# A change to a kernel

A Trainium2 kernel in Tile for eight cores. Each change is traced through the code before it is run; then its result is given, and at the end why.

## The inputs

From the reference program:

~~~python
D_MODEL = 1024
BATCH = 1
SEQ = 1024
DEPTH = 2
CHUNK = 64
Q_BLOCK = 128
N_MIXERS = 2
BRANCH_WIDTH = D_MODEL
IN_WIDTH = 4 * BRANCH_WIDTH
SB_HEADS = 16
SB_HEAD_DIM = BRANCH_WIDTH // SB_HEADS
DIFF_HEADS = 8
DIFF_HEAD_DIM = BRANCH_WIDTH // (2 * DIFF_HEADS)
N_DIFF_LAYERS = DEPTH // N_MIXERS
ALIBI_MAX_EXP = 8.0
RMS_EPS = 1e-6
NEG_INF = -1e30
kernel_name = "hybrid_stickbreak_diffattn_adaln_trunk"
_drawn_inputs = setup_float32
def setup_float32(seed: int = 0) -> dict:
    key = jax.random.key(0)
    ks = jax.random.split(key, 12)
    d = D_MODEL
    f = jnp.float32
    x = jax.random.normal(ks[0], (BATCH, SEQ, d), f)
    c = jax.random.normal(ks[1], (BATCH, d), f)
    w_ada = jax.random.normal(ks[2], (DEPTH, d, 3 * d), f) * (0.5 * d ** -0.5)
    b_ada = jax.random.normal(ks[3], (DEPTH, 3 * d), f) * 0.01
    g_pre = 1.0 + 0.1 * jax.random.normal(ks[4], (DEPTH, d), f)
    g_post = 1.0 + 0.1 * jax.random.normal(ks[5], (DEPTH, d), f)
    w_in = jax.random.normal(ks[6], (DEPTH, d, IN_WIDTH), f) * d ** -0.5
    w_out = jax.random.normal(ks[7], (DEPTH, BRANCH_WIDTH, d), f) * BRANCH_WIDTH ** -0.5
    diff_lambda = 0.1 * jax.random.normal(ks[8], (N_DIFF_LAYERS, 4, DIFF_HEAD_DIM), f)
    diff_subln = 1.0 + 0.1 * jax.random.normal(ks[9], (N_DIFF_LAYERS, 2 * DIFF_HEAD_DIM), f)
    return {"x": x, "c": c, "w_ada": w_ada, "b_ada": b_ada, "g_pre": g_pre, "g_post": g_post,
            "w_in": w_in, "w_out": w_out, "diff_lambda": diff_lambda, "diff_subln": diff_subln}
def setup_float32(seed=0):
    import zlib
    import numpy as np
    out = dict(_drawn_inputs(seed))
    spreads = {}
    factors = {'b_ada': 3.234}
    for name, (base, spread) in spreads.items():
        noise = np.random.default_rng([zlib.crc32(name.encode()), seed]).standard_normal(out[name].shape)
        drawn = base * np.exp(spread * noise) if base else spread * noise
        out[name] = __import__('jax').numpy.asarray(drawn.astype(out[name].dtype))
    for name, factor in factors.items():
        out[name] = (out[name] * factor).astype(out[name].dtype)
    return out
def setup_inputs():
    return {k: jnp.asarray(v).astype(jnp.bfloat16) for k, v in setup_float32(0).items()}
~~~

## The kernel

This version passes the check below.

~~~python
import math
import ml_dtypes
import numpy as np
import concourse.bass as bass
import concourse.tile as tile
from concourse import mybir
ALL = ("core_a", "core_b", "hbm")
AF = mybir.ActivationFunctionType
OP = mybir.AluOpType
BF = mybir.dt.bfloat16
FH = mybir.dt.float16
F32 = mybir.dt.float32
GROUPS = [list(range(8))]
EPS = 1e-6
PIECES = ((0, 2), (2, 1), (3, 1))
LAM_INIT = 0.8 - 0.6 * math.exp(-0.3)
def input_shard_spec():
    return {
        "w_ada": (None, None, ALL),
        "b_ada": (None, ALL),
    }
def _constants(nc):
    eye = np.eye(128, dtype=np.float32)
    r = np.arange(128)
    strict = np.where(r[:, None] >= r[None, :], -1e30, 0.0).astype(np.float32)
    cb = np.concatenate([eye, strict, np.ones((128, 128), np.float32)], axis=1).astype(ml_dtypes.bfloat16)
    later = np.where(r[:, None] >= r[None, :], -8.0, 0.0)
    ch = np.concatenate([later, np.full((128, 128), -8.0)], axis=1).astype(np.float16)
    pair = (r[:, None] % 32 == r[None, :] % 32).astype(np.float32)
    cf = np.concatenate([eye, pair], axis=1)
    m = np.arange(1024)
    dist = np.abs(m[None, :] - 896 - r[:, None]).astype(np.float64)
    hidden = (m[None, :] >= 960) & (r[:, None] < 64)
    tab = np.stack([np.where(hidden, -1e30, -8.0 * 2.0 ** -(h + 1) * dist) for h in range(8)])
    tab = tab.reshape(1024, 1024).astype(np.float32)
    return (
        nc.inline_tensor(cb, "const_bf"),
        nc.inline_tensor(ch, "const_fh"),
        nc.inline_tensor(cf, "const_f32"),
        nc.inline_tensor(tab, "const_alibi"),
    )
def weave(a, b, na=1, nb=1):
    a, b = iter(a), iter(b)
    live = [True, True]
    while any(live):
        for t, (g, n) in enumerate(((a, na), (b, nb))):
            for _ in range(n):
                if live[t]:
                    try:
                        next(g)
                    except StopIteration:
                        live[t] = False
        yield
def chain(*gens):
    for g in gens:
        yield from g
def run(g):
    for _ in g:
        pass
def idle(n):
    for _ in range(n):
        yield
def kernel(tc, ins, outs):
    nc = tc.nc
    eng = mybir.EngineType
    from contextlib import ExitStack
    with ExitStack() as es:
        pools = (
            es.enter_context(tc.tile_pool(name="one", bufs=1)),
            es.enter_context(tc.tile_pool(name="wk", bufs=2)),
            es.enter_context(tc.tile_pool(name="wk3", bufs=5)),
            es.enter_context(tc.tile_pool(name="big", bufs=2, space=bass.MemoryType.PSUM)),
            es.enter_context(tc.tile_pool(name="sm", bufs=4, space=bass.MemoryType.PSUM)),
        )
        with tc.manual_schedule(engines={eng.SP}):
            _body(tc, nc, ins, outs, *pools)
def _body(tc, nc, ins, outs, one, wk, wk3, big_p, sm_p):
    eng = mybir.EngineType
    manual = tc.manual_schedule(engines={eng.PE, eng.Activation})
    manual.__enter__()
    out = outs[0]
    x, c = ins["x"], ins["c"]
    w_in, w_out = ins["w_in"], ins["w_out"]
    cbf_d, cfh_d, cf32_d, alibi_d = _constants(nc)
    def big(dt=F32, shape=(128, 2, 512)):
        return big_p.tile(list(shape), dt, tag="big", name="big")
    def sm(shape, dt=F32):
        return sm_p.tile(list(shape), dt, tag="sm", name="sm")
    SYNC = mybir.DependencyInfo(mybir.DependencyClass.Sync, mybir.DependencyReason.DATA)
    def after(ins_, dep):
        tc.add_manual_dep(ins_.ins, dep.ins.name, SYNC, reason="keep bulk loads behind the exchange")
    ld = nc.sync.dma_start
    nc.scalar.preload_act_table_set("natural_log_exp_and_others")
    c_sb = one.tile([128, 8], BF, name="c_sb")
    nc.scalar.dma_start(out=c_sb[:], in_=c[:, :].rearrange("o (p k) -> p (o k)", k=8))
    bada = one.tile([1, 2, 384], BF, name="bada")
    nc.scalar.dma_start(out=bada[:], in_=ins["b_ada"][:, :].unsqueeze(0))
    wada = [one.tile([128, 8, 384], BF, tag="wada", name="wada0"), None]
    for k in range(0, 8, 4):
        nc.scalar.dma_start(
            out=wada[0][:, k : k + 4, :], in_=ins["w_ada"][0].rearrange("(p k) c -> p k c", k=8)[:, k : k + 4, :]
        )
    pid = nc.sync.partition_id()
    xo = one.tile([128, 1024], BF, name="xo")
    ld(
        out=xo[:],
        in_=x[0].rearrange("(q r f) c -> q r f c", q=4, r=8)[:, bass.ds(pid, 1), :, :].rearrange("q r f c -> (q r) f c"),
    )
    vec = one.tile([32, 128], BF, name="vec")
    ld(out=vec[0:16, :], in_=ins["g_pre"][:, :].rearrange("l (c p) -> (l c) p", p=128))
    ld(out=vec[16:32, :], in_=ins["g_post"][:, :].rearrange("l (c p) -> (l c) p", p=128))
    cbf = one.tile([128, 384], BF, name="cbf")
    ld(out=cbf[:], in_=cbf_d[:, :])
    ident_t = one.tile([128, 128], BF, name="ident")
    nc.gpsimd.memset(ident_t[:], 1.0)
    nc.gpsimd.affine_select(
        out=ident_t[:],
        in_=ident_t[:],
        pattern=[[-1, 128]],
        compare_op=OP.is_equal,
        fill=0.0,
        base=0,
        channel_multiplier=1,
    )
    win = [one.tile([128, 8, 4, 128], BF, name=f"win{l}") for l in range(2)]
    def load_win(l, m):
        return ld(
            out=win[l][:, :, m, :],
            in_=w_in[l, :, bass.ds(pid * 128 + m * 1024, 128)].rearrange("(k p) c -> p k c", p=128),
        )
    win_k = load_win(0, 1)
    wout = [one.tile([128, 8, 1024], BF, name="wout0"), None]
    cfh = one.tile([128, 256], FH, name="cfh")
    cf32 = one.tile([128, 256], F32, name="cf32")
    alibi = one.tile([128, 1024], F32, name="alibi")
    lamv = one.tile([128, 4, 64], BF, name="lamv")
    gsub_c = one.tile([128, 1], BF, name="gsub_c")
    def load_wout1():
        wout[1] = one.tile([128, 8, 1024], BF, tag="hw", name="wout1")
        ld(out=wout[1][:], in_=w_out[1].rearrange("(k p) c -> p k c", p=128))
    ident, strict, ones = ident_t[:], cbf[:, 128:256], cbf[:, 256:384]
    later8, ones8 = cfh[:, 0:128], cfh[:, 128:256]
    ident_f, pair_f = cf32[:, 0:128], cf32[:, 128:256]
    eps = one.tile([128, 1], F32, name="eps")
    nc.gpsimd.memset(eps[:], EPS)
    one_bf = one.tile([1, 1], BF, name="one_bf")
    nc.gpsimd.memset(one_bf[:], 1.0)
    def sigmoid_to(dst, src, tmp):
        nc.scalar.activation(out=tmp, in_=src, func=AF.Exp, scale=-1.0)
        nc.vector.tensor_scalar(tmp, tmp, 1.0, 1e30, OP.add, OP.min)
        nc.vector.reciprocal(dst, tmp)
    ce = one.tile([128, 8], F32, name="ce")
    sigmoid_to(ce[:], c_sb[:], ce[:])
    cond = one.tile([128, 8], BF, name="cond")
    after(win_k, nc.vector.tensor_tensor(cond[:], ce[:], c_sb[:], OP.mult))
    gv = one.tile([128, 32], F32, name="gv")
    svec, shvec, gate = [None, None], [None, None], [None, None]
    def ada(l):
        acc = [sm([128, 1])[:] for _ in range(3)]
        for k in range(8):
            for t in range(3):
                nc.tensor.matmul(
                    acc[t], wada[l][:, k, t * 128 : (t + 1) * 128], cond[:, k : k + 1], start=k == 0, stop=False
                )
            if k == 3:
                yield
        for t in range(3):
            nc.tensor.matmul(acc[t], bada[0:1, l, t * 128 : (t + 1) * 128], one_bf[:], start=False, stop=True)
        mine = one.tile([128, 3], F32, name=f"adamine{l}")
        for t in range(3):
            ada.evac = nc.vector.tensor_copy(mine[:, t : t + 1], acc[t])
        ac = one.tile([128, 8, 3], F32, name=f"adac{l}")
        with tc.collective(replica_groups=GROUPS, shared_outs=[ac[:]], sems=1) as cc:
            inc = cc.remote_dma_broadcast_einops(ac[:], mine[:], remote_sem=cc.sems[0], repeat="R p t -> S p R t")
            cc.wait_inc(cc.sems[0], inc, acquire=[ac[:]])
        ada_all[l] = ac[:].rearrange("p r t -> p (r t)")
        yield
        if l:
            scale_vec(l)
    ada_all = [None, None]
    def scale_vec(l):
        flat = ada_all[l]
        s = one.tile([128, 8], F32, name=f"s{l}")
        nc.vector.scalar_tensor_tensor(s[:], flat[:, 8:16], 1.0, gv[:, l * 8 : l * 8 + 8], OP.add, OP.mult)
        svec[l], shvec[l] = s, flat[:, 0:8]
        g = one.tile([128, 8], F32, name=f"gg{l}")
        nc.vector.tensor_tensor(g[:], flat[:, 16:24], gv[:, 16 + l * 8 : 24 + l * 8], OP.mult)
        gate[l] = g
    def rstd_to(dst, src, scale, e=None):
        nc.scalar.activation(out=dst, in_=src, func=AF.Ln, scale=scale, bias=(e or eps)[:])
        nc.scalar.activation(out=dst, in_=dst, func=AF.Exp, scale=-0.5)
    def per_ch(v):
        return v.unsqueeze(2).broadcast_to([128, 8, 64])
    h0 = one.tile([128, 2, 8, 2, 8, 32], BF, name="h0T", tag="hw")
    hT = [[h0[:, h] for h in range(2)], [None] * 3]
    def send_rows(cc, sem, dst, src):
        inc = 0
        for q in range(dst.shape[2]):
            inc += cc.remote_dma_broadcast_einops(
                dst[:, :, q, :, :], src[:, :, q * 32 : q * 32 + 32], remote_sem=sem, repeat="R p c f -> S p c R f"
            )
        return inc
    def gather_rows(dst, src):
        with tc.collective(replica_groups=GROUPS, shared_outs=[dst], sems=1) as cc:
            inc = send_rows(cc, cc.sems[0], dst, src)
            cc.wait_inc(cc.sems[0], inc, acquire=[dst])
    xoT = one.tile([128, 8, 128], F32, name="xoT")
    junk0 = wk.tile([128, 1024], BF, tag="th", name="junk")
    ss0 = one.tile([128, 1], F32, name="ss0")
    rs0 = one.tile([128, 1], F32, name="rs0")
    nc.scalar.activation(out=junk0[:], in_=xo[:], func=AF.Square, accum_out=ss0[:])
    rstd_to(rs0[:], ss0[:], 1.0 / 1024)
    xn = one.tile([128, 1024], BF, name="xn")
    nc.vector.tensor_scalar(xn[:], xo[:], rs0[:], None, OP.mult)
    g = ada(0)
    next(g)
    next(g)
    pt = sm([128, 8, 128], BF)
    for k in range(8):
        nc.tensor.transpose(pt[:, k, :], xn[:, k * 128 : (k + 1) * 128], ident)
    pgv = sm([128, 32], BF)
    nc.tensor.transpose(pgv[:], vec[:], ident[0:32, 0:32])
    nc.vector.tensor_copy(gv[:], pgv[:])
    scale_vec(0)
    ptr = sm([128, 8, 128], BF)
    for k in range(8):
        nc.tensor.transpose(ptr[:, k, :], xo[:, k * 128 : (k + 1) * 128], ident)
    after(load_win(0, 0), ada.evac)
    hs0 = [one.tile([128, 8, 64], BF, name=f"hs0{h}") for h in range(2)]
    tm = wk.tile([128, 8, 64], F32, name="t")
    nc.vector.tensor_tensor(tm[:], pt[:, :, 0:64], per_ch(svec[0][:]), OP.mult)
    mod = nc.vector.tensor_tensor(hs0[0][:], tm[:], per_ch(shvec[0]), OP.add)
    for k in range(8):
        nc.scalar.activation(
            out=hs0[1][:, k, :],
            in_=pt[:, k, 64:128],
            func=AF.Identity,
            scale=svec[0][:, k : k + 1],
            bias=shvec[0][:, k : k + 1],
        )
    with tc.collective(replica_groups=GROUPS, shared_outs=hT[0], sems=2) as cc:
        incs = [send_rows(cc, cc.sems[h], hT[0][h], hs0[h][:]) for h in range(2)]
        for h in range(2):
            cc.wait_inc(cc.sems[h], incs[h], acquire=[hT[0][h]])
    after(load_win(0, 3), mod)
    load_win(0, 2)
    ld(out=cfh[:], in_=cfh_d[:, :])
    with tc.issue_after(mod.ins):
        nc.vector.tensor_copy(xoT[:], ptr[:])
    run(g)
    qT = [one.tile([128, 1024], BF, name=f"qT{l}") for l in range(2)]
    kT = [one.tile([128, 1024], BF, name=f"kT{l}") for l in range(2)]
    vv = [one.tile([128, 8, 128], BF, name=f"vv{l}") for l in range(2)]
    gz0 = [one.tile([128, 512], F32, name=f"gz0{h}") for h in range(2)]
    zboth = one.tile([128, 2, 512], F32, name="zc", tag="z")
    zc = [zboth[:, h] for h in range(2)]
    def bulk_loads():
        wada[1] = one.tile([128, 8, 384], BF, tag="wada", name="wada1")
        src1 = ins["w_ada"][1].rearrange("(p k) c -> p k c", k=8)
        after(ld(out=wada[1][:], in_=src1), inproj_qk.first)
        ld(out=wout[0][:], in_=w_out[0].rearrange("(k p) c -> p k c", p=128))
        for m in range(4):
            load_win(1, m)
        ld(out=cf32[:], in_=cf32_d[:, :])
        ld(out=alibi[:], in_=alibi_d[bass.ds(pid * 128, 128), :])
        ld(out=lamv[:], in_=ins["diff_lambda"][0].partition_broadcast(128))
        ld(out=gsub_c[:], in_=ins["diff_subln"][0].unsqueeze(1))
    def inproj_qk(l, h):
        r0, n = (PIECES[h][0] * 256, PIECES[h][1] * 256) if l else (h * 512, 512)
        cols = slice(r0, r0 + n)
        for m in (1, 0):
            ps = sm([128, n])
            for k in range(8):
                mm = nc.tensor.matmul(ps[:], win[l][:, k, m, :], hT[l][h][:, k, :, :, :], start=k == 0, stop=k == 7)
                inproj_qk.first = inproj_qk.first or mm
                if k % 2 == 1:
                    yield
            if m == 1:
                nc.scalar.copy(kT[l][:, cols], ps[:])
            else:
                nc.vector.tensor_copy(qT[l][:, cols], ps[:])
    inproj_qk.first = None
    def inproj0_vz(h):
        ps = sm([128, 512])
        for k in range(8):
            nc.tensor.matmul(ps[:], win[0][:, k, 3, :], hT[0][h][:, k, :, :, :], start=k == 0, stop=k == 7)
            if k % 2 == 1:
                yield
        nc.scalar.activation(out=gz0[h][:], in_=ps[:], func=AF.Softplus, scale=-1.0)
        nc.vector.tensor_copy(zc[h], ps[:])
        ps = sm([128, 4, 128])
        for i in range(4):
            for k in range(8):
                nc.tensor.matmul(
                    ps[:, i, :], hT[0][h][:, k, i // 2, 4 * (i % 2) : 4 * (i % 2) + 4, :], win[0][:, k, 2, :], start=k == 0, stop=k == 7
                )
            yield
        nc.vector.tensor_copy(vv[0][:, 4 * h : 4 * h + 4, :], ps[:])
    def gates0(h):
        nc.scalar.activation(out=gz0[h][:], in_=gz0[h][:], func=AF.Exp, scale=-1.0)
        nc.gpsimd.tensor_tensor(gz0[h][:], gz0[h][:], zc[h], OP.mult)
    class Stick:
        def __init__(self, h):
            self.h, self.q0, self.nj = h, 512 * h, 4 * (h + 1)
            self.off = [max(0, 128 * j - self.q0) for j in range(self.nj)] + [512]
            sp = one.tile([128, self.nj, 2, 512], FH, name=f"sp{h}", tag="spb" if h else "hf10")
            st = [one.tile([128, 2, 512], FH, name=f"st{h}{j}") for j in range(2)]
            if h:
                sh = one.tile([128, 4, 2, 512], FH, name="st1", tag="hf11")
                st += [sh[:, j] for j in range(4)]
            self.sp, self.st = [sp[:, j] for j in range(self.nj)], st
            self.after = [None] * self.nj
        def logits(self, ps, j, stop):
            off, q0 = self.off, self.q0
            diag = 128 * j >= q0
            for hd in range(2):
                pr = slice(hd * 64, hd * 64 + 64)
                nc.tensor.matmul(
                    ps[:, hd, off[j] : 512],
                    kT[0][pr, j * 128 : (j + 1) * 128],
                    qT[0][pr, q0 + off[j] : q0 + 512],
                    start=True,
                    stop=stop and not diag,
                )
            if diag:
                for hd in range(2):
                    nc.tensor.matmul(ps[:, hd, off[j] : off[j] + 128], ident, strict, start=False, stop=stop)
        def spread(self):
            off, sp, st, after, nj = self.off, self.sp, self.st, self.after, self.nj
            for j in reversed(range(nj)):
                ps = big()
                self.logits(ps, j, True)
                nc.scalar.activation(
                    out=sp[j][:, :, off[j] :], in_=ps[:, :, off[j] :], func=AF.Softplus, scale=0.125
                )
                if j == nj - 2:
                    after[j] = sp[j + 1]
                elif j < nj - 2:
                    a, b = off[j + 1], off[j + 2]
                    if b > a:
                        nc.vector.tensor_copy(st[j][:, :, a:b], sp[j + 1][:, :, a:b])
                    nc.vector.tensor_tensor(st[j][:, :, b:], sp[j + 1][:, :, b:], after[j + 1][:, :, b:], OP.add)
                    after[j] = st[j]
                yield
        def attend(self, pc, ahead=1):
            qa, nq = PIECES[pc]
            lo, n = qa * 256 - self.q0, nq * 256
            hi, per = lo + n, 512 // n
            off = [max(o, lo) for o in self.off]
            nj = sum(o < hi for o in off)
            pv = sm([128, n])
            def weights(js):
                ps = big(shape=(128, 2, per, n))
                for i, j in enumerate(js):
                    for hd in range(2):
                        pr = slice(hd * 64, hd * 64 + 64)
                        nc.tensor.matmul(
                            ps[:, hd, i, off[j] - lo :],
                            kT[0][pr, j * 128 : (j + 1) * 128],
                            qT[0][pr, self.q0 + off[j] : self.q0 + hi],
                            start=i == 0,
                            stop=False,
                        )
                w = wk3.tile([128, 2, per, n], BF, tag="e", name="w")
                end = [len(js) - 1, js[-1] == nj - 1]
                for i, j in enumerate(js):
                    a, last = off[j] - lo, j == nj - 1
                    for hd in range(2):
                        if 128 * j >= self.q0 + lo:
                            nc.tensor.matmul(ps[:, hd, i, a : a + 128], ident, strict, start=False, stop=False)
                    for hd in range(2):
                        nc.tensor.matmul(
                            ps[:, hd, i, a:], later8, self.sp[j][:, hd, off[j] : hi], start=False, stop=last
                        )
                    if not last:
                        for hd in range(2):
                            nc.tensor.matmul(
                                ps[:, hd, i, off[j + 1] - lo :],
                                ones8,
                                self.after[j][:, hd, off[j + 1] : hi],
                                start=False,
                                stop=end == [i, last],
                            )
                groups = [js] if all(off[j] == lo for j in js) else [[j] for j in js]
                for gr in groups:
                    i0, i1, a = gr[0] - js[0], gr[-1] - js[0] + 1, off[gr[0]] - lo
                    nc.scalar.activation(
                        out=w[:, :, i0:i1, a:], in_=ps[:, :, i0:i1, a:], func=AF.Exp, scale=0.125
                    )
                return w
            def values(js, w):
                for i, j in enumerate(js):
                    a = off[j] - lo
                    for hd in range(2):
                        nc.tensor.matmul(
                            pv[hd * 64 : hd * 64 + 64, a:],
                            vv[0][:, j, hd * 64 : hd * 64 + 64],
                            w[:, hd, i, a:],
                            start=j == 0,
                            stop=j == nj - 1,
                        )
            todo = []
            for j0 in range(0, nj, per):
                js = list(range(j0, min(j0 + per, nj)))
                todo.append((js, weights(js)))
                if len(todo) > ahead:
                    values(*todo.pop(0))
                yield
            while todo:
                values(*todo.pop(0))
                yield
            y = one.tile([128, n], BF, name=f"y0{pc}")
            nc.vector.tensor_tensor(y[:], pv[:], gz0[self.h][:, lo:hi], OP.mult)
            y0[pc] = y
    y0 = [None] * 3
    def exchange(y, name):
        n = y.shape[-1] // 256
        yr = one.tile([128, 8, n * 32], BF, name=name)
        with tc.collective(replica_groups=GROUPS, shared_outs=[yr[:]], sems=1, stream="a2a") as cc:
            inc = 0
            for q in range(n):
                inc += cc.remote_dma_broadcast_einops(
                    yr[:, :, q * 32 : q * 32 + 32],
                    y[:, q * 256 : q * 256 + 256],
                    remote_sem=cc.sems[0],
                    rearrange="R p (S f) -> S p R f",
                )
            cc.wait_inc(cc.sems[0], inc, acquire=[yr[:]])
        return yr
    x1 = [one.tile([128, 8, 32 * n], F32, name=f"x1{pc}") for pc, (_, n) in enumerate(PIECES)]
    def outproj0(pc, yr):
        qa, nq = PIECES[pc]
        w = nq * 32
        def per_c(v):
            return v.unsqueeze(2).broadcast_to([128, 8, w])
        ps = sm([128, 8, w])[:]
        for n in range(8):
            for k in range(8):
                nc.tensor.matmul(
                    ps[:, n, :], wout[0][:, k, n * 128 : (n + 1) * 128], yr[:, k, :], start=k == 0, stop=k == 7
                )
            if n % 4 == 3:
                yield
        rs = wk.tile([128, 64], F32, name="rs64")
        rs_b = rs[:, 0:w].unsqueeze(1).broadcast_to([128, 8, w])
        def square(src):
            sq = wk.tile([128, 8, 64], BF, name="sq")
            nc.scalar.activation(out=sq[:, :, 0:w], in_=src, func=AF.Square)
            return sq
        def total(sq):
            dst = sm([128, w])
            for k in range(8):
                nc.tensor.matmul(dst[:], ones, sq[:, k, 0:w], start=k == 0, stop=k == 7)
            rstd_to(rs[:, 0:w], dst[:], 1.0 / 1024)
        sq = square(ps)
        t = wk.tile([128, 8, 64], F32, name="t")
        gy = t[:, :, 0:w]
        nc.vector.tensor_tensor(gy, ps, per_c(gate[0][:]), OP.mult)
        yield
        total(sq)
        nc.vector.tensor_tensor(gy, gy, rs_b, OP.mult)
        nc.vector.tensor_tensor(x1[pc][:], gy, xoT[:, :, qa * 32 : qa * 32 + w], OP.add)
        sq = square(x1[pc][:])
        t = wk.tile([128, 8, 64], F32, name="t")
        xs = t[:, :, 0:w]
        nc.vector.tensor_tensor(xs, x1[pc][:], per_c(svec[1][:]), OP.mult)
        yield
        total(sq)
        nc.vector.tensor_tensor(xs, xs, rs_b, OP.mult)
        hs = wk.tile([128, 8, 64], BF, name="hs")
        nc.vector.tensor_tensor(hs[:, :, 0:w], xs, per_c(shvec[1]), OP.add)
        hT[1][pc] = one.tile([128, 8, nq, 8, 32], BF, name=f"h1T{pc}", **({"tag": "hf10"} if pc == 0 else {}))
        gather_rows(hT[1][pc][:], hs[:, :, 0:w])
    gsub = one.tile([128, 1], F32, name="gsub")
    neglam = one.tile([128, 1], F32, name="neglam")
    def lam_setup():
        nc.vector.tensor_scalar(gsub[:], gsub_c[:], 1.0 - LAM_INIT, None, OP.mult)
        d = one.tile([128, 2], F32, name="lamd")
        pr = one.tile([128, 2, 64], F32, name="lampr")
        for i in range(2):
            nc.vector.tensor_tensor_reduce(
                pr[:, i, :], lamv[:, 2 * i, :], lamv[:, 2 * i + 1, :], 1.0, 0.0, OP.mult, OP.add, d[:, i : i + 1]
            )
        e = one.tile([128, 2], F32, name="lame")
        nc.scalar.activation(out=e[:], in_=d[:], func=AF.Exp)
        nc.vector.scalar_tensor_tensor(neglam[:], e[:, 1:2], -LAM_INIT, e[:, 0:1], OP.add, OP.subtract)
    def inproj1_vz(pc):
        qa, nq = PIECES[pc]
        for q in range(nq):
            ps = sm([128, 2, 2, 128])
            for ii in range(2):
                for k in range(8):
                    nc.tensor.matmul(
                        ps[:, ii, :, :],
                        hT[1][pc][:, k, q, 4 * ii : 4 * ii + 4, :],
                        win[1][:, k, 2:4, :],
                        start=k == 0,
                        stop=k == 7,
                    )
                yield
            t0 = 2 * (qa + q)
            nc.vector.tensor_copy(vv[1][:, t0 : t0 + 2, :], ps[:, :, 0, :])
            nc.scalar.copy(gz1[:, t0 : t0 + 2, :], ps[:, :, 1, :])
    def gates1(pc):
        qa, nq = PIECES[pc]
        z = gz1[:, 2 * qa : 2 * (qa + nq), :]
        thb = wk.tile([128, 4, 128], F32, tag="th", name="th")
        th = thb[:, 0 : 2 * nq, :]
        nc.vector.tensor_scalar(th, z, -80.0, None, OP.max)
        nc.scalar.activation(out=th, in_=th, func=AF.Exp, scale=-1.0)
        nc.scalar.activation(out=th, in_=th, func=AF.Ln, bias=1.0)
        nc.scalar.activation(out=th, in_=th, func=AF.Exp, scale=-1.0)
        nc.vector.tensor_tensor(z, th, z, OP.mult)
    y1 = [one.tile([128, 256], BF, name=f"y1{t}") for t in range(4)]
    class Diff:
        def __init__(self, i):
            self.i, self.W = i, 128 * (i + 1)
        def probs(self):
            i, W = self.i, self.W
            if W <= 512:
                b = big()
                lp = [b[:, 0, :], b[:, 1, :]]
            else:
                lp = [big(shape=(128, 1024))[:] for _ in range(2)]
            for a in range(0, W, 512):
                for n in range(2):
                    pr = slice(n * 64, n * 64 + 64)
                    nc.tensor.matmul(
                        lp[n][:, a : min(a + 512, W)],
                        qT[1][pr, i * 128 : (i + 1) * 128],
                        kT[1][pr, a : min(a + 512, W)],
                        start=True,
                        stop=True,
                    )
            self.es = []
            sums = []
            for n in range(2):
                lg = wk.tile([128, 1024], F32, tag="lg", name="lg")
                mx = wk3.tile([128, 1], F32, tag="mx", name="mx")
                nc.vector.tensor_tensor_reduce(
                    lg[:, 0:W], lp[n][:, 0:W], alibi[:, 1024 - W :], -0.125, 3.0e38, OP.add, OP.min, mx[:]
                )
                e = wk3.tile([128, 1024], BF, tag="e", name="e")
                sm_ = wk3.tile([128, 1], F32, tag="sumx", name="sumx")
                nc.scalar.activation(
                    out=e[:, 0:W], in_=lg[:, 0:W], func=AF.Exp, scale=-1.0, bias=mx[:], accum_out=sm_[:]
                )
                self.es.append(e)
                sums.append(sm_)
            sl = wk3.tile([128, 1], F32, tag="sl", name="sl")
            nc.vector.tensor_tensor(sl[:], sums[0][:], neglam[:], OP.mult)
            self.eb = wk3.tile([128, 1], F32, tag="eb", name="eb")
            nc.vector.scalar_tensor_tensor(self.eb[:], sums[0][:], EPS, sums[0][:], OP.mult, OP.mult)
            rc = wk3.tile([128, 1], F32, tag="rc", name="rc")
            nc.vector.reciprocal(rc[:], sums[1][:])
            d = wk3.tile([128, 128], BF, tag="d", name="d")
            nc.vector.tensor_scalar(d[:], ident, rc[:], sl[:], OP.mult, OP.mult)
            self.ds = [ident, d[:]]
        def combine(self):
            i = self.i
            self.wt = wk3.tile([128, 8, 128], BF, tag="e", name="wt")
            for a in range(0, i + 1, 4):
                b = min(a + 4, i + 1)
                wp = sm([128, 4, 128])
                for k in range(a, b):
                    for n in range(2):
                        nc.tensor.matmul(
                            wp[:, k - a, :],
                            self.es[n][:, k * 128 : (k + 1) * 128],
                            self.ds[n],
                            start=n == 0,
                            stop=n == 1,
                        )
                if a:
                    nc.vector.tensor_copy(self.wt[:, a:b, :], wp[:, 0 : b - a, :])
                else:
                    nc.scalar.copy(self.wt[:, a:b, :], wp[:, 0 : b - a, :])
        def values(self):
            i = self.i
            po = sm([128, 128])
            for k in range(i + 1):
                nc.tensor.matmul(po[:], self.wt[:, k, :], vv[1][:, k, :], start=k == 0, stop=k == i)
            junk = wk.tile([128, 128], BF, name="junk1")
            rs = wk.tile([128, 1], F32, name="rs1")
            nc.scalar.activation(out=junk[:], in_=po[:], func=AF.Square, accum_out=rs[:])
            rstd_to(rs[:], rs[:], 1.0 / 128, self.eb)
            self.yy = wk.tile([128, 128], BF, name="yy")
            nc.vector.scalar_tensor_tensor(self.yy[:], po[:], rs[:], gz1[:, i, :], OP.mult, OP.mult)
        def turn(self):
            i = self.i
            pt = sm([128, 128], BF)
            nc.tensor.transpose(pt[:], self.yy[:], ident)
            nc.vector.tensor_scalar(
                y1[i // 2][:, (i % 2) * 128 : (i % 2 + 1) * 128], pt[:], gsub[:], None, OP.mult
            )
    def diff(tiles):
        n = len(tiles)
        ds = [Diff(i) for i in tiles]
        for s in range(n + 3):
            if s < n:
                ds[s].probs()
                yield
            if 0 <= s - 3 < n:
                ds[s - 3].turn()
            if 0 <= s - 2 < n:
                ds[s - 2].values()
                yield
            if 0 <= s - 1 < n:
                ds[s - 1].combine()
                yield
    ggrow = one.tile([128, 256], F32, name="ggrow")
    x1r = [one.tile([128, 256], BF, name=f"x1r{t}") for t in range(4)]
    def final_prep():
        gb = one.tile([128, 8, 32], BF, name="gb")
        nc.vector.tensor_copy(gb[:], gate[1][:].unsqueeze(2).broadcast_to([128, 8, 32]))
        pg = sm([128, 256])
        for n in range(8):
            p0 = (n // 2) * 32
            nc.tensor.matmul(
                pg[p0 : p0 + 32, (n % 2) * 128 : (n % 2 + 1) * 128],
                gb[:, n, :],
                ident,
                start=True,
                stop=True,
                tile_position=(0, p0),
            )
        nc.vector.tensor_copy(ggrow[:], pg[:])
    def rows_back(pc):
        qa, nq = PIECES[pc]
        xb = wk.tile([128, 8, 64], BF, name="xb")
        nc.vector.tensor_copy(xb[:, :, 0 : nq * 32], x1[pc][:])
        for q in range(nq):
            pt = sm([128, 256], BF)
            for n in range(8):
                p0 = (n // 2) * 32
                nc.tensor.transpose(
                    pt[p0 : p0 + 32, (n % 2) * 128 : (n % 2 + 1) * 128],
                    xb[:, n, q * 32 : q * 32 + 32],
                    ident,
                    tile_position=(0, p0),
                )
            nc.vector.tensor_copy(x1r[qa + q][:], pt[:])
    def outproj1(t, yr):
        ps = sm([128, 256])[:]
        for k in range(8):
            for cg in range(4):
                nc.tensor.matmul(
                    ps[cg * 32 : cg * 32 + 32, :],
                    yr[:, k, :],
                    wout[1][:, k, cg * 256 : (cg + 1) * 256],
                    start=k == 0,
                    stop=k == 7,
                    tile_position=(0, cg * 32),
                )
        yield
        junk = wk.tile([128, 256], BF, name="junk2")
        ss = wk.tile([128, 1], F32, name="ss2")
        nc.scalar.activation(out=junk[:], in_=ps, func=AF.Square, accum_out=ss[:])
        tt = wk.tile([128, 256], F32, tag="t", name="t2")
        nc.vector.tensor_tensor(tt[:], ps, ggrow[:], OP.mult)
        yield
        pss = sm([128, 1])
        nc.tensor.matmul(pss[:], pair_f, ss[:], start=True, stop=True)
        rs = wk.tile([128, 1], F32, name="rs2")
        rstd_to(rs[:], pss[:], 1.0 / 1024)
        yield
        fin = wk.tile([128, 256], BF, name="fin")
        nc.vector.scalar_tensor_tensor(fin[:], tt[:], rs[:], x1r[t][:], OP.mult, OP.add)
        fa = one.tile([128, 8, 256], BF, name=f"fa{t}", tag=f"fa{t % 2}")
        with tc.collective(replica_groups=GROUPS, shared_outs=[fa[:]], sems=1, stream="out") as cc:
            inc = cc.remote_dma_broadcast_einops(
                fa[:], fin[:], remote_sem=cc.sems[0], repeat="R p f -> S p R f"
            )
            cc.wait_inc(cc.sems[0], inc, acquire=[fa[:]])
        for cg in range(4):
            nc.sync.dma_start(
                out=out[0, t * 256 : (t + 1) * 256, cg * 256 : (cg + 1) * 256].rearrange("(R r) c -> r R c", r=32),
                in_=fa[cg * 32 : cg * 32 + 32, :, :],
            )
    A, B = Stick(0), Stick(1)
    run(inproj_qk(0, 0))
    bulk_loads()
    run(inproj0_vz(0))
    run(weave(A.spread(), inproj_qk(0, 1), 1, 2))
    run(weave(chain(idle(2), B.spread()), inproj0_vz(1)))
    load_wout1()
    nc.scalar.preload_act_table_set("natural_log_exp_and_others")
    gates0(0)
    run(weave(A.attend(0), ada(1)))
    yr = [None] * 3
    yr[0] = exchange(y0[0], "yr00")
    gates0(1)
    gz1 = one.tile([128, 8, 128], F32, name="gz1", tag="z")
    final_prep()
    def step(*gs, n=1):
        for _ in range(n):
            for g in gs:
                next(g, None)
    o0 = outproj0(0, yr[0])
    at = B.attend(1)
    step(at)
    step(o0, n=3)
    step(at)
    step(o0)
    run(at)
    yr[1] = exchange(y0[1], "yr01")
    run(o0)
    at = B.attend(2)
    step(at, n=2)
    o1 = outproj0(1, yr[1])
    step(o1, n=3)
    step(at)
    step(o1)
    run(at)
    yr[2] = exchange(y0[2], "yr02")
    run(o1)
    lam_setup()
    gq = inproj_qk(1, 0)
    step(gq, n=4)
    o2 = outproj0(2, yr[2])
    step(o2, n=3)
    run(gq)
    step(o2)
    D = [Diff(i) for i in range(8)]
    D[0].probs()
    gv_ = inproj1_vz(0)
    step(gv_)
    run(o2)
    D[1].probs()
    run(gv_)
    gates1(0)
    D[0].combine()
    D[2].probs()
    run(inproj_qk(1, 1))
    D[0].values()
    D[1].combine()
    D[3].probs()
    run(inproj1_vz(1))
    D[0].turn()
    D[1].values()
    D[2].combine()
    run(inproj_qk(1, 2))
    D[7].probs()
    D[1].turn()
    y1r = [None] * 4
    y1r[0] = exchange(y1[0], "yr10")
    D[2].values()
    D[3].combine()
    run(inproj1_vz(2))
    D[6].probs()
    D[2].turn()
    D[3].values()
    gates1(2)
    D[7].combine()
    rows_back(0)
    D[3].turn()
    y1r[1] = exchange(y1[1], "yr11")
    D[5].probs()
    D[7].values()
    D[6].combine()
    gates1(1)
    f = outproj1(0, y1r[0])
    step(f, n=2)
    D[7].turn()
    D[4].probs()
    D[6].values()
    run(f)
    rows_back(1)
    D[5].combine()
    D[6].turn()
    y1r[3] = exchange(y1[3], "yr13")
    f = outproj1(1, y1r[1])
    step(f, n=2)
    D[5].values()
    D[4].combine()
    run(f)
    rows_back(2)
    D[5].turn()
    D[4].values()
    f = outproj1(3, y1r[3])
    step(f, n=2)
    D[4].turn()
    y1r[2] = exchange(y1[2], "yr12")
    run(f)
    run(outproj1(2, y1r[2]))
    manual.__exit__(None, None, None)
~~~

## The check

Each version is built for the chip and then run in the instruction-level simulator with its race detector on. The run must end, and the outputs must be finite and agree with the reference within bounds. A version can fail by a data race, a semaphore race, a deadlock, NaN or inf, wrong values, a read of memory that it has not written, or a refusal by the build. The simulator fills memory that was never written with NaN and refuses most reads of bytes that still belong to an earlier tile. Tile gives a tile its slot at its first write; tiles of one tag take their slots in the order in which the code first writes them, while other ready work may be reordered; a deadlock over slots is found when the kernel is built.

## Change 1, to the kernel above

~~~diff
--- before.py
+++ after.py
@@ -501,16 +501,15 @@
             t0 = 2 * (qa + q)
             nc.vector.tensor_copy(vv[1][:, t0 : t0 + 2, :], ps[:, :, 0, :])
             nc.scalar.copy(gz1[:, t0 : t0 + 2, :], ps[:, :, 1, :])
-    def gates1(pc):
-        qa, nq = PIECES[pc]
-        z = gz1[:, 2 * qa : 2 * (qa + nq), :]
-        thb = wk.tile([128, 4, 128], F32, tag="th", name="th")
-        th = thb[:, 0 : 2 * nq, :]
-        nc.vector.tensor_scalar(th, z, -80.0, None, OP.max)
+    def gates1(q, eng):
+        z = gz1[:, 2 * q : 2 * q + 2, :]
+        thb = wk.tile([128, 2, 128], F32, tag="th", name="th")
+        th = thb[:]
+        eng.tensor_scalar(th, z, -80.0, None, OP.max)
         nc.scalar.activation(out=th, in_=th, func=AF.Exp, scale=-1.0)
         nc.scalar.activation(out=th, in_=th, func=AF.Ln, bias=1.0)
         nc.scalar.activation(out=th, in_=th, func=AF.Exp, scale=-1.0)
-        nc.vector.tensor_tensor(z, th, z, OP.mult)
+        eng.tensor_tensor(z, th, z, OP.mult)
     y1 = [one.tile([128, 256], BF, name=f"y1{t}") for t in range(4)]
     class Diff:
         def __init__(self, i):
@@ -710,77 +709,79 @@
     o1 = outproj0(1, yr[1])
     step(o1, n=3)
     step(at)
+    gq = inproj_qk(1, 0)
+    step(gq, n=4)
     step(o1)
+    run(gq)
+    D = [Diff(i) for i in range(8)]
+    D[0].probs()
+    step(at)
+    lam_setup()
     run(at)
     yr[2] = exchange(y0[2], "yr02")
     run(o1)
-    lam_setup()
-    gq = inproj_qk(1, 0)
-    step(gq, n=4)
+    D[1].probs()
+    gv_ = inproj1_vz(0)
+    step(gv_, n=3)
     o2 = outproj0(2, yr[2])
     step(o2, n=3)
-    run(gq)
+    D[0].combine()
+    gates1(0, nc.gpsimd)
+    D[2].probs()
+    run(gv_)
     step(o2)
-    D = [Diff(i) for i in range(8)]
-    D[0].probs()
-    gv_ = inproj1_vz(0)
-    step(gv_)
-    run(o2)
-    D[1].probs()
-    run(gv_)
-    gates1(0)
-    D[0].combine()
-    D[2].probs()
-    run(inproj_qk(1, 1))
-    D[0].values()
     D[1].combine()
     D[3].probs()
+    gq = inproj_qk(1, 1)
+    step(gq, n=4)
+    run(o2)
+    gates1(1, nc.gpsimd)
+    run(gq)
+    D[0].values()
+    D[2].combine()
+    D[5].probs()
     run(inproj1_vz(1))
+    gates1(2, nc.gpsimd)
     D[0].turn()
     D[1].values()
-    D[2].combine()
+    D[3].combine()
     run(inproj_qk(1, 2))
     D[7].probs()
     D[1].turn()
     y1r = [None] * 4
     y1r[0] = exchange(y1[0], "yr10")
     D[2].values()
-    D[3].combine()
+    D[5].combine()
     run(inproj1_vz(2))
-    D[6].probs()
     D[2].turn()
     D[3].values()
-    gates1(2)
+    D[6].probs()
+    gates1(3, nc.vector)
     D[7].combine()
     rows_back(0)
     D[3].turn()
     y1r[1] = exchange(y1[1], "yr11")
-    D[5].probs()
+    D[5].values()
+    D[4].probs()
     D[7].values()
     D[6].combine()
-    gates1(1)
     f = outproj1(0, y1r[0])
     step(f, n=2)
+    D[5].turn()
     D[7].turn()
-    D[4].probs()
+    run(f)
     D[6].values()
-    run(f)
+    D[4].combine()
     rows_back(1)
-    D[5].combine()
+    f = outproj1(1, y1r[1])
+    step(f, n=2)
     D[6].turn()
     y1r[3] = exchange(y1[3], "yr13")
-    f = outproj1(1, y1r[1])
-    step(f, n=2)
-    D[5].values()
-    D[4].combine()
     run(f)
     rows_back(2)
-    D[5].turn()
     D[4].values()
-    f = outproj1(3, y1r[3])
-    step(f, n=2)
     D[4].turn()
     y1r[2] = exchange(y1[2], "yr12")
-    run(f)
+    run(outproj1(3, y1r[3]))
     run(outproj1(2, y1r[2]))
     manual.__exit__(None, None, None)
~~~

### Trace

1. Hunks, in order.
 - `gates1(pc)` becomes `gates1(q, eng)`. The tile of tag `th` shrinks to `[128, 2, 128]`, the slice is `gz1[:, 2*q : 2*q+2, :]`, and its two elementwise ops run on the given engine.
 - The layer-1 `inproj_qk(1, 0)`, the list `D` and `D[0].probs()` move in front of the end of `B.attend(2)`. `lam_setup()` now follows `D[0].probs()` and one `step(at)`.
 - `D[1].probs()`, `inproj1_vz(0)`, `o2` and the combines are re-interleaved. `D[5].probs()` comes before `D[7]`.
 - The four `gates1` calls use quarters 0 to 3, three on `nc.gpsimd` and one on `nc.vector`.
 - The tail reorders `D[4..7]`, `rows_back` and `outproj1`. Touched: tag `e` (5 slots), `sm` (4 slots), `big` (2 slots), `neglam`, `gz1`, `kT[1]`, `qT[1]`, `vv[1]`.

2. `gates1` operands. `gz1` and `th` are SBUF tiles from `one` and `wk`. The Trainium skill states that GpSimd cannot reach PSUM; none is named here. The ops are `tensor_scalar` with max and `tensor_tensor` with mult in F32. Quarter q=0 takes rows 0:2 and q=3 takes rows 6:8, inside the 8 of `gz1`. The largest `th` tile is no bigger than before. The operands are in order.

3. Does each quarter of `gz1` exist before its gate?
 - `inproj1_vz(0)` has nq=2 and yields once per `ii`. After `step(gv_, n=3)`, q=0 has done both yields and both copies (rows 0:2), and q=1 has done `ii=0`. So `gates1(0, nc.gpsimd)` reads written rows.
 - `run(gv_)` writes rows 2:4 before `gates1(1, ...)`.
 - `inproj1_vz(1)` has qa=2, t0=4, and writes rows 4:6 before `gates1(2, ...)`.
 - `inproj1_vz(2)` writes rows 6:8 before `gates1(3, nc.vector)`.
 The consumers agree: `D[0].values()` and `D[1].values()` use rows 0 and 1, `D[2]` and `D[3]` use rows 2 and 3 after `gates1(1)`, and `D[5].values()` uses row 5 after `gates1(2)`. All are covered.

4. Does `inproj_qk(1, 0)` have its input when moved up? It reads `hT[1][0]`, which is assigned and gathered at the end of `outproj0(0, ...)`. `run(o0)` stands before `at = B.attend(2)`, so the tile exists. `step(gq, n=4)` runs the eight matmuls of m=1 up to the yield at k=7; `run(gq)` then copies `kT[1]` and produces `qT[1]` for columns 0:512. `D[0].probs()` has W=128 and reads columns 0:128 of both, after `run(gq)`.

5. Every read in `D[0].probs()` at its new place.
 - `alibi` is loaded in `bulk_loads()`.
 - `lp`, `lg`, `mx`, `e` and `sums` are made inside.
 - Next comes `nc.vector.tensor_tensor(sl[:], sums[0][:], neglam[:], OP.mult)`. Who writes `neglam`?
 - The declaration is `neglam = one.tile([128, 1], F32, name="neglam")`, with no memset. The only write is the last line of `lam_setup()`: `nc.vector.scalar_tensor_tensor(neglam[:], e[:, 1:2], -LAM_INIT, e[:, 0:1], OP.add, OP.subtract)`.
 - Before the change `lam_setup()` ran ahead of `gq` and so ahead of `D[0].probs()`. After it the order is `run(gq)`, `D = [...]`, `D[0].probs()`, `step(at)`, `lam_setup()`.
 - The generators run between contain no call of `lam_setup`, and there is no other call site. Functions are called directly, so the `sl` read is recorded ahead of the only write.

6. Could something still make that read come after the write? Dependencies come from access history in code order. A read followed by a write is a write-after-read: the later write is made to wait for the read. That ordering pins the wrong order rather than repairing it. The vector engine is not under `manual_schedule`, but reordering of ready work cannot carry the write past a read of the same tile recorded earlier. Moreover a tile takes its slot at its first write, so at this read `neglam` has no slot given by a write. The read is of 128 unwritten floats, on every schedule. The suspicion stands.

7. Consequence if the bytes are merely NaN: `sl` feeds `d[:]` through `tensor_scalar(d[:], ident, rc[:], sl[:], ...)`, then `D[0].combine()`. The first event is still the read itself.

8. Slots of tag `e`, five deep, from `attend(2)`: w0, w1, w2, D0e0, D0e1, w3, D1e0, D1e1, D0wt, D2e0, D2e1, D1wt, D3e0, D3e1. The 14th tile takes D0wt's slot, which `D[0].values()` reads later in the code. Do ACT and PE then wait on each other?
 - ACT stops at D3's second exp. PE has before `D[0].values()` the matmuls of `inproj_qk(1, 1)` and the `total` of `run(o2)`, whose `square` was issued on ACT earlier, in `step(o2)`.
 - The `sm` tiles in that stretch are gq m=1, the `total` result, gq m=0 and `po`: four for four slots, and the preceding `wp` is evacuated by a `scalar.copy` ahead of D3's exps. PE reaches `D[0].values()` and frees the slot.
 - D5e1 waits in the same way on D1wt. PE needs one `inproj1_vz(1)` tile, the `pt` of `D[0].turn()` and `po`: three slots.
 - D7e1 waits on D2wt, with only `D[1].turn()` ahead of `D[2].values()`.
 No cycle shows.

9. `D[5].combine()` has two chunks (k 0:4 and 4:6). Its `wt` needs a slot while D3wt, D7e0, D7e1, D5e0 and D5e1 are live. PE can finish both chunks using two `sm` slots before the copy, which releases D5e0 and D5e1. Later, D4e1 takes D5wt's slot after `D[5].values()`, which is coded ahead of `D[4].probs()`.

10. Ranges for the moved probs: `D[5]` has W=768 and comes after `inproj_qk(1, 1)` filled 512:768; `D[7]` comes after `inproj_qk(1, 2)`; `D[6]` and `D[4]` follow. `exchange(y1[3])` follows the turns of 6 and 7, and `exchange(y1[2])` those of 4 and 5. These hold.

11. Weighing: the reordered gates, slots and exchanges close. The fault is the read of `neglam` in `D[0].probs()` ahead of its sole writer, certain on every schedule. The expected first failure is an access to a tile never written. A build complaint about an unplaced tile, or NaN in `sl`, would be the same fault seen under another name and is less likely.

Verdict before the run: it reads memory that it has not written, or goes out of bounds (chance of passing: 3 in 100).

### Result

The version read memory that it had not written, or went out of bounds.

~~~text
concourse.bass_interp.WorkerFailure: Worker process crashed during simulation: 1 (exit code 1), 2 (exit code 1), 3 (exit code 1), 4 (exit code 1), 5 (exit code 1), 6 (exit code 1), 7 (exit code 1), 8 (exit code 1)
Worker 1 raised RuntimeError: Attempt to read data for sbuf tensor neglam_267 (id: 52) accessed memory that's uninitialized
(The other workers' errors are in this exception's `raised`, and on stderr.)
~~~

## Trying a fix

Step 5 found this fault: `neglam_267` in the message is the tile `neglam`, and the uninitialized read is the `sl` multiply in `D[0].probs()`. The repair must record `lam_setup()` before that first reader, so the call moves just above the list `D`.

~~~diff
--- before.py
+++ after.py
@@ -714,8 +714,8 @@
     step(o1)
     run(gq)
+    lam_setup()
     D = [Diff(i) for i in range(8)]
     D[0].probs()
     step(at)
-    lam_setup()
     run(at)
     yr[2] = exchange(y0[2], "yr02")
~~~

`lam_setup()` reads only `lamv` and `gsub_c`, both loaded in `bulk_loads()`, and takes no `sm`, `big` or `e` slot, so moving it leaves the slot order unchanged. Its Exp now stands before the ones of `D[0]` on ACT and waits only for vector work and loads. The remaining risk is a slot cycle or race in the reordered tail; a recount of the 28 `e` tiles finds none. Chance of passing: 86 in 100.

The patched version passed the check.

The run confirms that one moved call closes the read; it was not run on a chip. The patch cures the fault and gives up only the late place of `lam_setup()`, a line of the change. Any place after `bulk_loads()` and before `D[0].probs()` would supply the value. "the 28 `e` tiles" counts from `attend(2)`; `attend(0)` and `attend(1)` add seven, so the tag has 35.

## Why change 1 failed

The deciding rule comes from the code and the check's terms: Tile orders conflicting accesses to one tile as the code makes them, so a write coded after a read can only be held behind it. Before the change, `lam_setup()` stood ahead of `gq` and thus of every `probs()`.

The result on a chip would be harmed (not run): by the code, whatever the bytes held would scale `sl`, then `d`, and so `D[0]`'s combined weights for the first 128 rows. `D[1]` onward would read the right value.

The trace in hindsight. Step 5 decided it: it named the reader, the sole writer and the new call order, and step 6 showed that scheduling cannot put the write first. The recounts hold: in tag `e`, counted from `attend(2)`, the 14th tile is `D[3]`'s second exp and takes the slot of the 9th, `D[0]`'s `wt`; the 17th and 20th take those of `D[1]`'s and `D[2]`'s `wt`; three steps of `inproj1_vz(0)` complete rows 0:2 of `gz1`.

The result settles step 11's doubt: the build went through, and the simulator stopped at the read rather than at a NaN. The patched version, which moves only the `lam_setup()` call, passed with the rest of the reordering in place, which agrees with what steps 3, 8, 9 and 10 found for the gates, slots and column ranges. No step rested on left-out lines.

To carry over. When a change hoists a consumer call in a hand-ordered schedule, list every tile that the call reads and find each one's first writer in the new order, setup functions such as `lam_setup()` included. Tile keeps the code's order between a conflicting read and write of one tile and does not supply a write that comes later.
